# A change to a kernel

A Trainium2 kernel in raw Bass. Each change is traced through the code before it is run; then its result is given, and at the end why.

## The inputs

From the reference program:

~~~python
D_MODEL = 1024
BATCH = 1
SEQ = 256
DEPTH = 2
N_EVEN = (DEPTH + 1) // 2
N_ODD = DEPTH // 2
N_SUB = 3
RMS_EPS = 1e-6
FFN_RES = 0.5
D_FF = ((8 * D_MODEL // 3 + 127) // 128) * 128
POOL_WINDOWS = (2, 4, 8, 16)
POOL_GROUPS = len(POOL_WINDOWS)
POOL_DIM = D_MODEL // 2
POOL_GROUP_DIM = POOL_DIM // POOL_GROUPS
D_SSM = D_MODEL
SSD_HEADDIM = 64
SSD_HEADS = D_SSM // SSD_HEADDIM
SSD_GROUPS = 2
D_STATE = 128
CONV_K = 4
CONV_DIM = D_SSM + 2 * SSD_GROUPS * D_STATE
SSD_CHUNK = 128
IN_AB = POOL_DIM + D_SSM + CONV_DIM + SSD_HEADS
OUT_AB = POOL_DIM + D_SSM
MLA_HEADS = 16
QK_NOPE = 64
QK_ROPE = 32
V_DIM = 64
Q_LORA = 768
KV_LORA = 256
IN_MLA = Q_LORA + KV_LORA + QK_ROPE
ROPE_THETA = 10000.0
Q_BLOCK = 128
DEPTH_2 = 1
MEM_LEN = 256
HEAD_DIM = 64
N_HEADS = D_MODEL // HEAD_DIM
N_KV_GROUPS = 4
HEADS_PER_GROUP = N_HEADS // N_KV_GROUPS
CMP_BLOCK = 32
CMP_STRIDE = 16
SEL_BLOCK = 64
SEL_TOP_N = 16
WINDOW = 512
SEL_Q_CHUNK = 16
CONV_CH = D_MODEL
CONV_WIDTH = 31
def setup_inputs(seed=0):
    out = dict(first_inputs(seed))
    for name, value in second_inputs(seed + 1).items():
        if name != "x":
            out[name + "_2"] = value
    return out
def setup_inputs(seed=0):
    import zlib
    import numpy as np
    out = dict(_drawn_inputs(seed))
    spreads = {}
    factors = {'pool_scale': 6.117,
     'ssd_conv_b': 7.591,
     'ssd_d': 8.0,
     'ssd_norm_g': 4.305,
     'mla_q_norm_g': 8.0,
     'mla_kv_norm_g': 8.0,
     'norm_mix_g_2': 6.385,
     'conv_dw_b_2': 11.392,
     'conv_ln_g_2': 23.351,
     'conv_ln_b_2': 21.917,
     'cmp_pos_2': 3.568,
     'norm_x_g_2': 168.146,
     'norm_ffn_g_2': 11.502,
     'final_norm_g_2': 22.836}
    for name, (base, spread) in spreads.items():
        noise = np.random.default_rng([zlib.crc32(name.encode()), seed]).standard_normal(out[name].shape)
        drawn = base * np.exp(spread * noise) if base else spread * noise
        out[name] = __import__('jax').numpy.asarray(drawn.astype(out[name].dtype))
    for name, factor in factors.items():
        out[name] = (out[name] * factor).astype(out[name].dtype)
    return out
~~~

## The kernel

This version passes the check below. Parts that the changes do not touch are left out, as marked.

~~~python
from contextlib import ExitStack
import math
import numpy as np
import concourse.bass as bass
from concourse import mybir
F32 = mybir.dt.float32
F32R = mybir.dt.float32r
I32 = mybir.dt.int32
ALU = mybir.AluOpType
ACT = mybir.ActivationFunctionType
AX = mybir.AxisListType.X
P = 128
D = 1024
L = 256
QT = L // P
KT = D // P
FF = 2816
FT = FF // P
FG = FT // 2
# ... lines 20 to 32 left out
CONST = [("ident", 128), ("upper", 128), ("ssd_mask", 128), ("causal", 256), ("ones", 128), ("sel", 1),
# ... lines 34 to 43 left out
N_BLOCKS = 5 * FG * 6 + (1 + 16 + 8) + 12 + (1 + 8 + 6 + 3 + 4 + 8) + (1 + 16 + 8 + 2 + 2 + 2 + 2 + 2 + 2 + 8 + 8 + 8 + 8) \
    + (8 + 8 + 8 + 8)
BY_TILE = 368
def build(nc, a):
    n_stream = N_BLOCKS
    ctx = ExitStack()
    with ctx:
# ... lines 51 to 57 left out
            def up(self, by=1):
                self.n += by
                return by
# ... lines 61 to 84 left out
        ps = [ctx.enter_context(nc.psum_tensor(f"ps{i}", [P, 512], F32)) for i in range(8)]
# ... lines 86 to 88 left out
        def cs(name, lo=0, hi=None, rows=P):
            s, e = CST[name]
            return cst[0:rows, s + lo:(e if hi is None else s + hi)]
        def sm(name, lo=0, hi=None, rows=slice(0, P)):
            s, e = SML[name]
            return small[rows, s + lo:(e if hi is None else s + hi)]
        def ar(at, *shape, parts=slice(0, P)):
            n = int(np.prod(shape))
            assert at + n <= AW, (at, shape)
# ... lines 98 to 103 left out
        ident = cs("ident")
        V, A, T, G = Count("vector_steps"), Count("scalar_steps"), Count("tensor_steps"), Count("pool_steps")
        landed = [sem(f"block_landed{i}") for i in range(RING)]
        pair_bias = [sem(f"pair_bias_landed{i}") for i in range(3)]
        hi_done, lo_done, used = sem("block_hi_done"), sem("block_lo_done"), sem("block_used")
# ... lines 109 to 118 left out
        E, VE, TE, GE = nc.scalar, nc.vector, nc.tensor, nc.gpsimd
        blocks = {"pe": 0, "hi": 0, "lo": 0}
# ... lines 121 to 151 left out
        def _(sp):
# ... lines 153 to 156 left out
            def in_order(lo, hi):
                with sp.Fori(lo, hi) as i:
# ... lines 159 to 182 left out
        def _(pool):
            for dst, src in ((cols[:, :], a["cols"]), (cst[:, :], a["const"])):
                pool.dma_start(dst, src).then_inc(first_in.sem, first_in.up(16))
            for dst, src in ((x[:, :, :], a["x"].rearrange("(q p) d -> p q d", p=P)),
# ... lines 187 to 189 left out
                pool.dma_start(dst, src).then_inc(inputs.sem, inputs.up(16))
# ... lines 191 to 194 left out
        PRE = 4
        modp = ar(1616, MODC)
        mraw = [[ar(2128 + (2 * pair + half) * 4 * MODC, 4, MODC) for half in range(2)] for pair in range(3)]
        def mod_pair(c):
            return c % 3 if isinstance(c, int) and c < PRE else 1
        def mod_load(act, half, c, extra=0):
            if isinstance(c, int) and c < 3:
                pass
            elif isinstance(c, int) and c <= PRE:
# ... lines 204 to 210 left out
        def mod_landings(c):
            if isinstance(c, int) and c < PRE:
                return 16 * (c // 3 + 1)
            return c * 16 - 16 * (PRE - 2)
# ... lines 215 to 228 left out
        def mod_turn(pe, c, first=False):
# ... lines 230 to 232 left out
            for j in range(4):
                last = TE.matmul(ps[7][:, j:j + 1], modp[:, j * P:(j + 1) * P], cs("ones", 0, 1), start=True, stop=True)
# ... lines 235 to 248 left out
        def bias_tables():
            @block.tensor
            def _(pe):
                pe.wait_ge(V.sem, V.n)
                pe.wait_ge(G.sem, G.n)
                pe.wait_ge(inputs.sem, inputs.n)
                TE.matmul(ps[0][0:16, :], relx, oh, start=True, stop=True).then_inc(T.sem, T.up())
                for q in range(QT):
                    for n in range(N_CMP):
                        d0 = 256 + q * P - (16 * n + 31)
                        last = TE.matmul(ps[1][:, (q * 16 + n) * 16:(q * 16 + n + 1) * 16], ohd[:, d0:d0 + P],
                                         relx[0:32, :], start=True, stop=True)
                last.then_inc(T.sem, T.up())
            @block.vector
            def _(dve):
                dve.wait_ge(T.sem, T.n)
                dve.wait_ge(used, blocks["pe"])
                VE.tensor_copy(u_keep[:, :], ps[0][0:16, 0:384]).then_inc(V.sem, V.up())
                for q in range(QT):
                    VE.tensor_copy(biasc[:, q, 0:N_CMP, :],
                                     ps[1][:, q * 256:q * 256 + N_CMP * 16].rearrange("p (n h) -> p n h", h=16)).then_inc(V.sem, V.up())
        def normalize(src, dst, src_ready, landed_first=None):
            pooled = {}
            halves = (slice(0, 512), slice(512, 1024))
            for q in range(QT):
# ... lines 274 to 281 stand in the diff
                        act.wait_ge(V.sem, src_ready[q, f])
                        E.activation(dst(q)[:, fs], src(q)[:, fs], ACT.Square, scale=1.0 / 32,
                                       accum_out=st[:, 2 * q + f:2 * q + f + 1]).then_inc(A.sem, A.up())
                @block.gpsimd
                def _(pool):
                    pool.wait_ge(A.sem, A.n)
                    GE.tensor_scalar(st[:, 8 + q:9 + q], st[:, 2 * q:2 * q + 1], st[:, 2 * q + 1:2 * q + 2], EPS,
                                       ALU.add, ALU.add).then_inc(G.sem, G.up())
                    pool.wait_ge(G.sem, G.n)
                    GE.tensor_tensor(st[:, 16 + q:17 + q], st[:, 8 + q:9 + q], st[:, 60:61], ALU.pow).then_inc(G.sem, G.up())
                pooled[q] = G.n
            @block.vector
            def _(dve):
                for q in range(QT):
                    dve.wait_ge(G.sem, pooled[q])
                    for f, fs in enumerate(halves):
                        VE.tensor_scalar(dst(q)[:, fs], src(q)[:, fs], st[:, 16 + q:17 + q], None, ALU.mult).then_inc(V.sem, V.up())
                        src_ready[q, f] = V.n
        XN = AW - 2048
        first_norm = {(q, f): V.n for q in range(QT) for f in range(2)}
        for c in range(PRE):
# ... lines 303 to 327 left out
        def _(act):
            for half in range(2):
                mod_load(act, half, PRE, extra=8 * PRE)
# ... lines 331 to 333 left out
        def turn(src, n_kt, segs=None, scale=None, shift=None, kt0=0, dst=None, ready=None, done=False, mods_before=0):
            src_ready = ready or {(q, f): V.n for q in range(QT) for f in range(2)}
            if segs and segs[0] == (0, D):
                if not done:
                    normalize(src, dst, src_ready)
                src = dst
            elif segs:
                n = len(segs)
                @block.scalar
                def _(act):
                    act.wait_ge(V.sem, V.n)
                    act.wait_ge(A.sem, A.n)
                    for q in range(QT):
                        for s, (b, e) in enumerate(segs):
                            E.activation(dst(q)[:, b:e], src(q)[:, b:e], ACT.Square,
                                           accum_out=st[:, q * n + s:q * n + s + 1]).then_inc(A.sem, A.up())
                @block.vector
                def _(dve):
                    dve.wait_ge(A.sem, A.n)
                    for q in range(QT):
                        for s, (b, e) in enumerate(segs):
                            i = q * n + s
                            VE.tensor_scalar(st[:, 8 + i:9 + i], st[:, i:i + 1], 1.0 / (e - b), EPS,
                                               ALU.mult, ALU.add).then_inc(V.sem, V.up())
                @block.gpsimd
                def _(pool):
                    pool.wait_ge(V.sem, V.n)
                    GE.tensor_tensor(st[:, 16:16 + 2 * n], st[:, 8:8 + 2 * n],
                                       st[:, 60:61].to_broadcast([P, 2 * n]), ALU.pow).then_inc(G.sem, G.up())
                @block.vector
                def _(dve):
                    dve.wait_ge(G.sem, G.n)
                    for q in range(QT):
                        for s, (b, e) in enumerate(segs):
                            i = q * n + s
                            VE.tensor_scalar(dst(q)[:, b:e], src(q)[:, b:e], st[:, 16 + i:17 + i], None, ALU.mult).then_inc(V.sem, V.up())
                        for f in range(2):
                            src_ready[q, f] = V.n
                src = dst
            def pair_slot(kt):
                return (tmp if kt < 4 else act_s)[:, (kt // 2) % 2, :]
# ... lines 375 to 401 stand in the diff
                        dve.wait_ge(T.sem, turned_at[kt])
                        dve.wait_ge(A.sem, entry[1])
                        if done and kt == 0:
                            dve.wait_ge(V.sem, entry[0])
                        if scale is None:
                            VE.tensor_copy(slot, bank).then_inc(V.sem, V.up())
                        elif shift is None:
                            VE.tensor_scalar(slot, bank, scale(kt), None, ALU.mult).then_inc(V.sem, V.up())
                        else:
                            VE.tensor_scalar(slot, bank, scale(kt), shift(kt), ALU.mult, ALU.add).then_inc(V.sem, V.up())
                    emptied[kt] = V.n
                else:
                    @block.scalar
                    def _(act):
                        act.wait_ge(T.sem, turned_at[kt])
                        act.wait_ge(V.sem, entry[0])
                        if scale is None:
                            E.activation(slot, bank, ACT.Copy).then_inc(A.sem, A.up())
                        elif shift is None:
                            E.activation(slot, bank, ACT.Copy, scale=scale(kt)).then_inc(A.sem, A.up())
                        else:
                            E.activation(slot, bank, ACT.Identity, scale=scale(kt), bias=shift(kt)).then_inc(A.sem, A.up())
                    emptied[kt] = A.n
            def split_pair(kt):
                src2 = pair_slot(kt)
                hi2 = t_hi[:, kt0 + kt:kt0 + kt + 2, :].rearrange("p a b -> p (a b)")
                @block.scalar
                def _(act):
                    act.wait_ge(V.sem, emptied[kt])
                    act.wait_ge(A.sem, emptied[kt + 1])
                    E.activation(hi2, src2, ACT.Copy).then_inc(A.sem, A.up())
                hi_step[kt] = hi_step[kt + 1] = A.n
            def split_rest(kt):
                src2 = pair_slot(kt)
                hi2 = t_hi[:, kt0 + kt:kt0 + kt + 2, :].rearrange("p a b -> p (a b)")
                lo2 = t_lo[:, kt0 + kt:kt0 + kt + 2, :].rearrange("p a b -> p (a b)")
                @block.vector
                def _(dve):
# ... lines 440 to 448 stand in the diff
                if kt:
                    split_rest(kt - 2)
            split_rest(n_kt - 2)
            turned["at"] = (V.n, A.n)
            pay_splits()
        def split_T(src, kt, n):
            @block.scalar
            def _(act):
                act.wait_ge(V.sem, V.n)
                act.wait_ge(T.sem, T.n)
                act.wait_ge(used, blocks["pe"])
                E.activation(t_hi[:, kt:kt + n, :].rearrange("p a b -> p (a b)"), src, ACT.Copy).then_inc(A.sem, A.up())
            @block.vector
            def _(dve):
                dve.wait_ge(A.sem, A.n)
                VE.tensor_tensor(t_lo[:, kt:kt + n, :].rearrange("p a b -> p (a b)"), src,
                                   t_hi[:, kt:kt + n, :].rearrange("p a b -> p (a b)").bitcast(F32), ALU.subtract).then_inc(V.sem, V.up())
            for k in range(kt, kt + n):
                kt_ready[k] = (V.n, A.n)
        rows_made = [0]
        gate_diag = ar(AW - 1024, KT, P)
        def gate_start(kind):
            rows_made[0] += 1
            @block.vector
            def _(dve):
# ... lines 474 to 479 left out
                VE.tensor_tensor(gate_diag, ident.unsqueeze(1).to_broadcast([P, KT, P]),
                                 modc[:, kind[0]:kind[0] + 8].unsqueeze(2).to_broadcast([P, KT, P]),
                                 ALU.mult).then_inc(diag_made, 1)
        def gate_products(pe):
            pe.wait_ge(diag_made, rows_made[0])
            for k in range(2):
                last = TE.matmul(ps[6 + k][:, :], cs("ones"),
# ... lines 487 to 492 left out
        def triple(out, xh, xl, wh, wl, w_first, start, stop):
            for i, (xx, ww) in enumerate(((xh, wh), (xl, wh), (xh, wl))):
                lhs, rhs = (ww, xx) if w_first else (xx, ww)
                last = TE.matmul(out, lhs, rhs, start=start and i == 0, stop=stop and i == 2)
            return last
        def rows_product(n_kt, width, kt0=0, kind=None, put_off=False, chained=False, tile_of=None):
# ... lines 499 to 502 left out
            n_blk = -(-n_kt // per)
# ... lines 504 to 507 left out
            for group in groups:
                blocks["pe"] += len(group)
                @block.tensor
                def _(pe):
# ... lines 512 to 514 left out
                    for q in range(QT):
                        qs = slice(q * P, (q + 1) * P)
# ... lines 517 to 519 left out
                        for i in group:
# ... lines 521 to 523 left out
                            for j in range(min(per, n_kt - i * per)):
# ... lines 525 to 528 left out
                                for f in range(hv):
                                    ws = slice(j * width + f * 512, j * width + f * 512 + wd)
                                    last = triple(ps[q * 2 + f][:, 0:wd], t_hi[:, tile(k), qs], t_lo[:, tile(k), qs],
                                                  w_hi[:, s, ws], w_lo[:, s, ws], False, k == 0, k == n_kt - 1)
# ... lines 533 to 542 left out
                if kind is not None and group[0] == 1:
                    gate_start(kind)
                if kind is not None and group[0] == 3:
# ... lines 546 to 553 left out
        def narrow_product(n, bank):
            h = blocks["pe"]
            blocks["pe"] += 1
            s = h % RING
            fresh = turned["at"] == (V.n, A.n)
            turned["at"] = (V.n, A.n + 1) if fresh else (0, 0)
            @block.tensor
            def _(pe):
                if not fresh:
                    pe.wait_ge(V.sem, V.n)
                    pe.wait_ge(A.sem, A.n)
                pe.wait_ge(lo_done, h + 1)
                for k in range(KT):
                    if fresh:
                        pe.wait_ge(V.sem, kt_ready[k][0])
                        pe.wait_ge(A.sem, kt_ready[k][1])
                    ws = slice(k * n, (k + 1) * n)
                    last = triple(bank[0:n, 0:L], t_hi[:, k, :], t_lo[:, k, :], w_hi[:, s, ws], w_lo[:, s, ws], True,
                                  k == 0, k == KT - 1)
                last.then_inc(used, 1)
            next_split()
            @block.scalar
            def _(act):
                act.wait_ge(T.sem, T.n)
                act.wait_ge(used, blocks["pe"])
                act.wait_ge(V.sem, V.n)
                E.activation(tmp[0:n, 0, 0:L], bank[0:n, 0:L], ACT.Copy).then_inc(A.sem, A.up())
            acc_free[0] = acc_free[1] = (V.n, A.n)
# ... lines 582 to 593 left out
        def narrow_turn(n, bank):
            @block.tensor
            def _(pe):
                pe.wait_ge(A.sem, A.n)
                for q in range(QT):
                    last = TE.transpose(bank[:, q * n:(q + 1) * n], tmp[0:n, 0, q * P:(q + 1) * P], ident[0:n, 0:n])
                last.then_inc(T.sem, T.up())
        def columns_product(n_tiles, evac, chained=False):
            fresh = turned["at"] == (V.n, A.n)
            for pair in range(n_tiles // 2):
# ... lines 604 to 611 left out
                            if pair >= 2 or chained:
                                pe.wait_ge(V.sem, bank_free[pair % 2][0])
                                pe.wait_ge(A.sem, bank_free[pair % 2][1])
                            elif not fresh:
                                pe.wait_ge(V.sem, V.n)
                                pe.wait_ge(A.sem, A.n)
                        pe.wait_ge(lo_done, h + 1)
                        wv_hi = w_hi[:, s, :].rearrange("p (k c) -> p k c", c=P)
                        wv_lo = w_lo[:, s, :].rearrange("p (k c) -> p k c", c=P)
                        for k in range(KT):
                            if pair == 0 and half == 0 and fresh:
                                pe.wait_ge(V.sem, kt_ready[k][0])
                                pe.wait_ge(A.sem, kt_ready[k][1])
                            last = triple(bank[:, half * L:(half + 1) * L], t_hi[:, k, :], t_lo[:, k, :],
                                          wv_hi[:, k, :], wv_lo[:, k, :], True, k == 0, k == KT - 1)
                        last.then_inc(used, 1)
                    if half == 0:
                        next_split()
                at_v, at_a = V.n, A.n
# ... lines 631 to 645 stand in the diff
            A0, V0 = A.n, V.n
            fresh = turned["at"] == (V.n, A.n)
            def slot(j):
                return (h0 + j) % RING
            def pe_body(pe, i, first, last_body, mod):
                for t in range(2):
                    for which in range(2):
                        j = 2 * t + which
                        pe.wait_ge(lo_done, h0 + j + 1 + RING * i)
                        if which == 0 and not (first and call == 0):
                            pe.wait_ge(gated, hb + 2 * i + (t - 1))
                        wh = w_hi[:, slot(j), :].rearrange("p (k c) -> p k c", c=P)
                        wl = w_lo[:, slot(j), :].rearrange("p (k c) -> p k c", c=P)
                        for k in range(KT):
                            if first and j == 0 and fresh:
                                pe.wait_ge(V.sem, kt_ready[k][0])
                                pe.wait_ge(A.sem, kt_ready[k][1])
                            last = triple(ps[4 + t][:, which * L:(which + 1) * L], t_hi[:, k, :], t_lo[:, k, :],
                                          wh[:, k, :], wl[:, k, :], True, k == 0, k == KT - 1)
                        last.then_inc(used, 1)
                        if last_body and t == 0 and which == 0 and residual is not None:
                            gate_products(pe)
                if last_body:
                    for q in range(QT):
                        qs = slice(q * P, (q + 1) * P)
                        for t in range(2):
# ... lines 672 to 675 left out
                            for f in range(2):
                                fs = slice(f * 512, (f + 1) * 512)
                                last = triple(ps[2 * q + f][:, :], g_hi[:, t, qs], g_lo[:, t, qs],
                                              w_hi[:, slot(j), fs], w_lo[:, slot(j), fs], False, False, t == 1)
                            if q == 1:
                                last.then_inc(used, 1)
                        if q == 0:
                            last.then_inc(T.sem, T.up())
                            acc_step[0] = T.n
                            if mod is not None:
                                if residual is not None:
# ... lines 687 to 689 left out
                for t in range(2):
# ... lines 691 to 693 left out
                    for q in range(QT):
                        qs = slice(q * P, (q + 1) * P)
                        for f in range(2):
                            fs = slice(f * 512, (f + 1) * 512)
                            last = triple(ps[2 * q + f][:, :], g_hi[:, t, qs], g_lo[:, t, qs],
                                          w_hi[:, slot(j), fs], w_lo[:, slot(j), fs], False,
                                          first and t == 0, last_body and t == 1)
                    last.then_inc(used, 1)
                    if t == 0 and mod is not None:
                        mod_turn(pe, mod)
            def hi_next(act, i, j, static):
# ... lines 705 to 710 left out
                s = slot(j)
# ... lines 712 to 714 left out
            def lo_next(dve, i, j, static):
# ... lines 716 to 721 left out
                s = slot(j)
# ... lines 723 to 725 left out
            def act_body(act, i, static, mod, more):
                for t in range(2):
                    hi_next(act, i, 2 * t, static)
                    if t == 0 and static and i == FG - 1 and residual is not None:
                        gate_keep(act, residual)
# ... lines 731 to 735 left out
                    if mod is not None and more:
                        mod_load(act, t, mod + 1)
                if not (static and i == FG - 1):
                    hi_next(act, i, 4, static)
                    hi_next(act, i, 5, static)
            def dve_body(dve, i, static, mod):
                for t in range(2):
                    if mod is not None:
                        mod_products(dve, mod, range(4 * t, 4 * t + 2))
                    lo_next(dve, i, 2 * t, static)
                    if mod is not None:
# ... lines 747 to 754 left out
                late = static and i == FG - 1
                if not late:
                    lo_next(dve, i, 4, static)
                if mod is not None:
# ... lines 759 to 761 left out
            def emit(lo, hi, mod_of):
                loop = hi - lo > 1
                @block.tensor
                def _(pe):
                    if lo == 0 and not fresh:
                        pe.wait_ge(V.sem, V0)
                        pe.wait_ge(A.sem, A0)
                    if loop:
                        with pe.Fori(lo, hi) as i:
                            pe_body(pe, i, False, False, mod_of(i))
                    else:
                        pe_body(pe, lo, lo == 0, lo == FG - 1, mod_of(lo))
                @block.scalar
                def _(act):
                    if loop:
                        with act.Fori(lo, hi) as i:
                            act_body(act, i, False, mod_of(i), True)
                    else:
                        m = mod_of(lo)
                        act_body(act, lo, True, m, m is not None and lo + 1 < n_mod)
                @block.vector
                def _(dve):
                    if loop:
                        with dve.Fori(lo, hi) as i:
                            dve_body(dve, i, False, mod_of(i))
                    else:
                        dve_body(dve, lo, True, mod_of(lo))
            def with_mod(i):
                return i + mod0
            def no_mod(i):
                return None
            if n_mod:
                blocks["hi"] = h0 + RING
                emit(0, 1, with_mod)
                if n_mod == FG:
                    emit(1, FG - 1, with_mod)
                    if residual is not None:
                        gate_start(residual)
                    emit(FG - 1, FG, with_mod)
                else:
                    emit(1, n_mod - 1, with_mod)
                    emit(n_mod - 1, n_mod, with_mod)
                    for i in range(n_mod, FG):
                        if i == FG - 1 and residual is not None:
                            gate_start(residual)
                        emit(i, i + 1, no_mod)
            else:
                emit(0, 1, no_mod)
                emit(1, FG - 1, no_mod)
                if residual is not None:
                    gate_start(residual)
                emit(FG - 1, FG, no_mod)
# ... lines 814 to 819 stand in the diff
            for q in range(QT):
                @block.vector
                def _(dve):
                    if q == 0:
                        dve.wait_ge(T.sem, acc_step[0])
                        dve.wait_ge(A.sem, A.n)
                    else:
                        dve.wait_ge(T.sem, T.n)
                        dve.wait_ge(used, blocks["pe"])
                    product = (tmp if q == 0 else act_s)
                    if kind is not None:
                        dve.wait_ge(row_kept, rows_made[0])
                        for f in range(2):
                            VE.tensor_tensor(product[:, f, :], ps[2 * q + f][:, :], grow[:, f * 512:(f + 1) * 512],
                                               ALU.mult).then_inc(V.sem, V.up())
                    for f in range(2):
                        fs = slice(f * 512, (f + 1) * 512)
                        if kind is not None:
                            dve.wait_ge(V.sem, V.n - 1)
# ... lines 839 to 842 left out
        def norm_x(gain, mods=None, ready=None, mods_before=0):
            if mods is not None:
# ... lines 845 to 853 left out
                turn(lambda q: x[:, q, :], KT, [(0, D)], lambda k: sg[:, k:k + 1], lambda k: modc[:, sh + k:sh + k + 1],
                     dst=lambda q: ar(XN, QT, D)[:, q, :], ready=ready or dict(x_ready), done=ready is not None,
                     mods_before=mods_before)
            else:
                turn(lambda q: x[:, q, :], KT, [(0, D)], lambda k: gain(k, 1), None,
                     dst=lambda q: ar(XN, QT, D)[:, q, :], ready=dict(x_ready))
        def mod_at(layer, which):
            return layer * 72 + which * 8
        owed[0] = RING - 2
        norm_x(lambda k, n: col("norm_g", k, n), (mod_at(0, 0), mod_at(0, 1)), ready=first_norm, mods_before=PRE)
        ffn(0, FG, PRE, (mod_at(0, 2), 0.5))
        norm_x(lambda k, n: col("norm_g", 8 + k, n), (mod_at(0, 3), mod_at(0, 4)), mods_before=PRE + FG)
        xb = ar(0, 12, 259)
        xc = ar(3108, 12, L)
        up = ar(6180, 4, 272)
        zt = ar(7268, QT, D)
        xdt, xde = ar(0, QT, D), ar(2048, D)
        xs = ar(9316, QT, D)
        ys = ar(11364, QT, D)
        btok = ar(13412, 2, P)
        s0 = 13668
        dtr, dtm, dte, dtu, dtv, adt, acs, eacs = (ar(s0 + 32 * k, QT, 16) for k in range(8))
        flat = {id(v): ar(s0 + 32 * k, 32) for k, v in enumerate((dtr, dtm, dte, dtu, dtv, adt, acs, eacs))}
        alog, dend = ar(s0 + 256, 16), ar(s0 + 272, 16)
        decay = ar(13960, 2, 512)
        state = ar(14984, D)
        narrow_product(16, ps[0])
        @block.gpsimd
        def _(pool):
            pool.wait_ge(T.sem, T.n)
            pool.wait_ge(used, blocks["pe"])
            GE.memset(xb[:, :, 0:3], 0.0).then_inc(G.sem, G.up())
            GE.memset(up[:, :, 0:16], 0.0).then_inc(G.sem, G.up())
        def step_sizes():
            narrow_turn(16, ps[7])
            @block.vector
            def _(dve):
                dve.wait_ge(T.sem, T.n)
                dve.wait_ge(used, blocks["pe"])
                for q in range(QT):
                    VE.tensor_tensor(dtr[:, q, :], ps[7][:, q * 16:(q + 1) * 16], rowv[:, 0:16], ALU.add).then_inc(V.sem, V.up())
                dve.wait_ge(V.sem, V.n)
                VE.tensor_scalar(dtu, dtr, -1.0, None, ALU.mult).then_inc(V.sem, V.up())
                VE.tensor_scalar(dtm, dtr, 0.0, None, ALU.max).then_inc(V.sem, V.up())
                dve.wait_ge(V.sem, V.n)
                VE.tensor_tensor(dtu, dtu, dtr, ALU.min).then_inc(V.sem, V.up())
            @block.scalar
            def _(act):
                act.wait_ge(V.sem, V.n)
# ... lines 903 to 992 left out
        rows_product(KT, D, chained=True, put_off=True)
# ... lines 994 to 1001 left out
        def _(pe):
            pe.wait_ge(V.sem, V.n)
            for c in range(QT):
                TE.matmul(ps[7][:, c * 16:(c + 1) * 16], cs("upper"), adt[:, c, :], start=True, stop=True)
            TE.matmul(ps[7][:, 32:48], cs("ones"), adt[:, 0, :], start=True, stop=True).then_inc(T.sem, T.up())
            for g in range(4):
                if g == 0:
                    pe.wait_ge(small_in.sem, small_in.n)
                TE.matmul(ps[4 + g // 2][:, (g % 2) * L:(g % 2 + 1) * L], sm("pool_w", g * P, (g + 1) * P),
# ... lines 1011 to 1024 left out
        for n in range(5):
# ... lines 1026 to 1029 left out
            def _(pe):
# ... lines 1031 to 1035 left out
                for k in range(tiles):
                    last = TE.transpose(bank[:, k * P:(k + 1) * P], xc[:, t0 + k, q * P:(q + 1) * P], ident)
# ... lines 1038 to 1074 left out
        def _(pe):
            pe.wait_ge(A.sem, A.n)
            for c in range(QT):
                for g in range(2):
                    last = TE.matmul(ps[6][:, (2 * c + g) * P:(2 * c + g + 1) * P], xc[:, 8 + g, c * P:(c + 1) * P],
                                     xc[:, 10 + g, c * P:(c + 1) * P], start=True, stop=True)
            pe.wait_ge(V.sem, V.n)
            for g in range(2):
                last = TE.matmul(ps[4 + g][:, :], btok[:, g, :], xde[:, g * 512:(g + 1) * 512], start=True, stop=True)
# ... lines 1084 to 1095 left out
        def sums_on_all_rows(n):
            @block.tensor
            def _(pe):
                pe.wait_ge(V.sem, less_at.get(n - 2, state_at))
                for h in range(4):
                    last = TE.matmul(ps[6 + n % 2][:, h * P:(h + 1) * P],
# ... lines 1102 to 1122 left out
        for n in range(-1, 8):
# ... lines 1124 to 1127 left out
            if n < 0:
                @block.tensor
                def _(pe):
                    for g_ in range(2):
                        last = TE.matmul(ps[4 + g_][:, :], xc[:, 10 + g_, P:2 * P], state[:, g_ * 512:(g_ + 1) * 512],
# ... lines 1133 to 1144 left out
            def _(pe):
                pe.wait_ge(V.sem, decay_at[n])
                for h in range(4):
                    hh = 4 * quad + h
                    last = TE.matmul(ps[2 * c + g][:, (hh % 8) * 64:(hh % 8 + 1) * 64],
# ... lines 1150 to 1186 left out
                                   zt[:, 1, g * 512:(g + 1) * 512], ALU.mult).then_inc(V.sem, V.up())
        turn(lambda q: ys[:, q, :], KT, [(0, 512), (512, 1024)], lambda k: col("ssd_norm", k), None,
             dst=lambda q: xs[:, q, :])
        mod_first(PRE + FG)
        between = [0]
        def left_over():
            between[0] += 1
            if between[0] in (4, 5, 6, 7):
                @block.vector
                def _(dve):
                    mod_products(dve, PRE + FG, range(2 * between[0] - 8, 2 * between[0] - 6))
            if between[0] == 9:
                @block.tensor
                def _(pe):
                    pe.wait_ge(row_kept, rows_made[0])
                    mod_turn(pe, PRE + FG)
                @block.vector
                def _(dve):
                    mod_add(dve, PRE + FG)
# ... lines 1206 to 1216 stand in the diff
            at = [0]
            for kts in spans:
                at.append(at[-1] + P * len(kts))
            width = at[-1]
            prep_done, prep_free, exp_done, sc_free, pt_done, pt_evac, out_done = {}, {}, {}, {}, {}, {}, {}
            s_used, pv_done = {}, {}
            start = (V.n, A.n)
            for step in range(n + 3):
                h = step
                if prepare is not None and h < n:
                    prepare(h, prep_done, prep_free, start)
                h = step - 1
                if 0 <= h < n:
                    bank = ps[2 + h % 2]
                    sl = act_s[:, h % 2, 0:width]
                    nm, sums = st[:, 20 + 4 * (h % 2):22 + 4 * (h % 2)], st[:, 32 + 2 * (h % 4):34 + 2 * (h % 4)]
                    @block.tensor
                    def _(pe):
                        pe.wait_ge(V.sem, sc_free.get(h - 2, start[0]))
                        pe.wait_ge(A.sem, prep_done.get(h, start[1]))
                        for q, kts in enumerate(spans):
                            steps = scores(h, q, kts)
                            for i, (lhs, rhs) in enumerate(steps):
                                last = TE.matmul(bank[:, at[q]:at[q + 1]], lhs, rhs, start=i == 0,
# ... lines 1241 to 1244 left out
                    def _(dve):
                        dve.wait_ge(T.sem, prep_free[h])
                        if bias is None:
# ... lines 1248 to 1253 left out
                        else:
                            for q, (lo, hi, b) in enumerate(bias(h)):
                                VE.tensor_tensor_reduce(out=sl[:, lo:hi], in0=bank[:, lo:hi], in1=b, scale=-scale,
# ... lines 1257 to 1260 left out
                    def _(act):
                        act.wait_ge(V.sem, V.n)
                        for q in range(QT):
                            E.activation(sl[:, at[q]:at[q + 1]], sl[:, at[q]:at[q + 1]], ACT.Exp,
                                         scale=1.0 if bias is None else -1.0,
# ... lines 1266 to 1268 left out
                if 0 <= h < n:
# ... lines 1270 to 1272 left out
                    def _(pe):
                        pe.wait_ge(A.sem, exp_done[h])
                        pe.wait_ge(A.sem, pt_evac.get(h - 2, 0))
                        for k in range(width // P):
                            last = TE.transpose(pbank[:, k * P:(k + 1) * P], sl[:, k * P:(k + 1) * P], ident)
# ... lines 1278 to 1285 left out
                if 0 <= h < n:
# ... lines 1287 to 1289 left out
                    def _(pe):
                        pe.wait_ge(A.sem, pt_evac[h])
                        pe.wait_ge(V.sem, out_done.get(h - 2, start[0]))
                        for q, kts in enumerate(spans):
                            for i, kt in enumerate(kts):
                                c = at[q] + i * P
                                last = TE.matmul(obank[:, q * dv:(q + 1) * dv], tmp[:, h % 2, c:c + P], values(h, kt),
# ... lines 1297 to 1305 left out
        norm_x(lambda k, n: col("norm_g", 32 + k, n), (mod_at(1, 3), mod_at(1, 4)))
# ... lines 1307 to 1317 left out
        narrow_product(32, ps[4])
# ... lines 1319 to 1354 left out
        def rope(dve, dst, src, q, heads, out1, out2):
# ... lines 1356 to 1358 left out
            x1, x2 = src[:, :, 0:16], src[:, :, 16:32]
# ... lines 1360 to 1367 left out
        rows_product(KT, D, put_off=True)
# ... lines 1369 to 1388 left out
        rows_product(6, D, put_off=True)
# ... lines 1390 to 1403 left out
        for part in range(2):
            rows_product(2, D, kt0=6, chained=True, put_off=True)
            def keep_kv(q):
                for f in range(2):
                    src = ps[2 * q + f][:, :].rearrange("p (h d) -> p h d", d=P)
# ... lines 1409 to 1411 left out
                    E.activation(k3[:, h0:h0 + 4, 0:64], src[:, :, 0:64], ACT.Copy).then_inc(A.sem, A.up())
                    E.activation(v3[:, h0:h0 + 4, :], src[:, :, 64:128], ACT.Copy).then_inc(A.sem, A.up())
            keep_rows(keep_kv)
        def mla_prepare(h, done, free, start):
            bank = ps[h % 2]
            @block.tensor
            def _(pe):
                pe.wait_ge(V.sem, start[0])
                pe.wait_ge(A.sem, done.get(h - 2, start[1]))
                for i, src in enumerate((qm, kf)):
                    for q in range(QT):
                        last = TE.transpose(bank[0:96, (2 * i + q) * P:(2 * i + q + 1) * P],
                                            src[:, q, h * 96:(h + 1) * 96], ident)
                last.then_inc(T.sem, T.up())
            @block.scalar
            def _(act):
# ... lines 1428 to 1431 left out
                done[h] = A.n
# ... lines 1433 to 1444 left out
        rows_product(KT, D, kind=(mod_at(1, 5), 1.0), put_off=True)
        add_residual((mod_at(1, 5), 1.0))
        norm_x(lambda k, n: col("norm_g", 40 + k, n), (mod_at(1, 6), mod_at(1, 7)))
        ffn(3, 0, 0, (mod_at(1, 8), 0.5))
# ... lines 1449 to 1478 left out
                                                  in1=grow[:, fs], op0=ALU.mult, op1=ALU.mult).then_inc(V.sem, V.up())
                        x_ready[q, f] = V.n
        norm_rows("g_first")
        norm_x(lambda k, n: col("mix", k, n))
        qT = ar(0, KT, L)
        kd = [ar(2048, 4, L), ar(3072, 4, L)]
        vd = [ar(4096, QT, L), ar(4608, QT, L)]
        gattn = ar(5120, KT, L)
        cin = ar(7168, KT, 286)
        cv = ar(9456, KT, L)
        gconv = ar(11504, KT, L)
        cmp_in = [ar(13552, 4, L), ar(14576, 4, L)]
        gates = ar(15600, QT, 48)
        TAPS = 2
        kcmp = ar(15700, 64)
        scale64 = 1.0 / math.sqrt(64.0)
        zc = ar(15764, 64)
        coef = ar(15828, QT, 16)
        cm, csum = ar(15860, QT, 16), ar(15892, QT, 16)
        pc_t = ar(13552, 4, L)
        bias_of = [ar(at, 2, L) for at in (14576, 15088, 15952)]
        vcmp = grow[:, :].rearrange("p (g n) -> p g n", g=4)
        narrow_product(48, ps[0])
        @block.gpsimd
        def _(pool):
            pool.wait_ge(T.sem, T.n)
            pool.wait_ge(used, blocks["pe"])
            pool.wait_ge(V.sem, V.n)
            GE.memset(cin[:, :, 0:30], 0.0).then_inc(G.sem, G.up())
            GE.memset(grow[:, :], 0.0).then_inc(G.sem, G.up())
        kcmp_at = [0]
        cin_step = {}
        cin_at = V.n
        pending = [(pair, lo, min(31, lo + TAPS)) for pair in range(KT // 2) for lo in range(0, 31, TAPS)]
        def next_taps():
            if pending and 2 * pending[0][0] + 1 in cin_step:
                taps(*pending.pop(0))
        meanwhile.append(next_taps)
        def evac_conv(pair, bank):
            s = act_s[:, pair % 2, 0:L]
            @block.scalar
            def _(act):
                act.wait_ge(T.sem, T.n)
                act.wait_ge(used, blocks["pe"])
                act.wait_ge(V.sem, cin_step.get(pair - 2, cin_at))
# ... lines 1524 to 1537 left out
        def taps(pair, lo, hi):
            @block.vector
            def _(dve):
                dve.wait_ge(G.sem, G.n)
                for k in range(lo, hi):
# ... lines 1543 to 1559 left out
        def evac_cmp_in(pair, bank):
# ... lines 1561 to 1563 left out
            def _(act):
                act.wait_ge(T.sem, T.n)
                act.wait_ge(used, blocks["pe"])
                for half in range(2):
                    src = b3[64 * half:64 * half + 64]
                    E.activation(dst[0:64, half:4:2, :], src, ACT.Copy).then_inc(A.sem, A.up())
                    E.activation(dst[64:128, half:4:2, 0:L - 1], src[:, :, 1:L], ACT.Copy).then_inc(A.sem, A.up())
# ... lines 1571 to 1599 left out
        for kind in range(2):
            src, zk = cmp_in[kind], zc_of[kind]
            @block.tensor
            def _(pe):
                pe.wait_ge(A.sem, cmp_in_at)
                for lp in range(16):
                    w = sm("w1", (kind * 16 + lp) * 64, (kind * 16 + lp + 1) * 64)
                    TE.matmul(cmp_z[kind][0:64, 0:60], w, src[:, :, 2 * lp:2 * lp + 16 * (N_CMP - 1) + 1:16],
                              start=lp == 0, stop=lp == 15)
                for lp in range(16):
                    w = sm("w1", (kind * 16 + lp) * 64, (kind * 16 + lp + 1) * 64)
                    last = TE.matmul(cmp_pos[kind][0:64, 0:1], w, sm("pos", kind * 16 + lp, kind * 16 + lp + 1),
# ... lines 1612 to 1636 left out
        def _(pe):
            for kind in range(2):
# ... lines 1639 to 1641 left out
                if kind == 0:
                    TE.matmul(cmp_o[0][0:64, 0:60], w, zk[0:64, 0:60], start=True, stop=True).then_inc(T.sem, T.up())
                else:
                    for g in range(4):
                        last = TE.matmul(cmp_o[1][0:N_CMP, g * 64:(g + 1) * 64], zk[0:64, g * N_CMP:(g + 1) * N_CMP], w,
# ... lines 1647 to 1714 left out
        def _(pe):
            pe.wait_ge(A.sem, kcmp_at[0])
            for q in range(QT):
                for h in range(HEADS):
                    b = 64 * (h % 2)
                    c = q * 256 + (h // 2) * 32
                    last = TE.matmul(ps[4 + h % 2][:, c:c + N_CMP], qT[b:b + 64, h // 2, q * P:(q + 1) * P],
# ... lines 1722 to 1773 left out
        def _(pe):
            pe.wait_ge(V.sem, probs_at)
            for q in range(QT):
                for g in range(4):
                    last = TE.transpose(ps[6 + q][:, g * P:(g + 1) * P], act_s[:, q, g * P:(g + 1) * P], ident)
# ... lines 1779 to 1795 left out
        def pass_scores(n):
# ... lines 1797 to 1799 left out
            def _(pe):
# ... lines 1801 to 1805 left out
                for q, (lo, hi) in enumerate(in_q):
                    last = TE.matmul(ps[2 + n % 2][:, lo:hi], qT[b:b + 64, pr, q * P:(q + 1) * P],
                                     kd[br][b:b + 64, h // 4, 0:hi - lo], start=True, stop=True)
# ... lines 1809 to 1812 left out
            def _(dve):
# ... lines 1814 to 1816 left out
                for q, (lo, hi) in enumerate(in_q):
                    bias = bias_of[pr % 3][:, h % 2, L - (hi - lo):L]
                    VE.tensor_tensor_reduce(out=act_s[:, n % 2, lo:hi], in0=ps[2 + n % 2][:, lo:hi], in1=bias, scale=-1.0,
# ... lines 1820 to 1824 left out
            def _(act):
                act.wait_ge(V.sem, sc_read[n])
                for q, (lo, hi) in enumerate(in_q):
                    E.activation(act_s[:, n % 2, lo:hi], act_s[:, n % 2, lo:hi], ACT.Exp, scale=-1.0,
# ... lines 1829 to 1837 left out
        def pass_scale(n):
# ... lines 1839 to 1842 left out
            def _(dve):
# ... lines 1844 to 1848 left out
                for q, (lo, hi) in enumerate(in_q):
                    VE.tensor_scalar(act_s[:, n % 2, lo:hi], act_s[:, n % 2, lo:hi], rinv[:, q:q + 1], None,
                                       ALU.mult).then_inc(V.sem, V.up())
            scaled[n] = V.n
        def pass_turn(n):
            @block.tensor
            def _(pe):
                pe.wait_ge(V.sem, scaled[n])
                pe.wait_ge(A.sem, pt_kept.get(n - 2, pc_at))
                for k in range(3):
                    last = TE.transpose(ps[4 + n % 2][:, k * P:(k + 1) * P], act_s[:, n % 2, k * P:(k + 1) * P], ident)
# ... lines 1860 to 1866 left out
        def pass_values(n):
# ... lines 1868 to 1871 left out
            def _(pe):
                if n % 4 == 0:
                    pe.wait_ge(A.sem, o_kept.get(pr - 2, pc_at))
                    TE.matmul(bank[:, 0:L], vcmp[:, g, (pr % 2) * P:(pr % 2 + 1) * P], pc_t[:, g, :], start=True, stop=False)
                pe.wait_ge(A.sem, pt_kept[n])
                for kt in (1, 0):
                    last = TE.matmul(bank[rows, kt * P:L], vd[br][:, kt, g * 64:(g + 1) * 64],
# ... lines 1879 to 1905 left out
        assert fill_at[0] == 32 and not fill_todo and not lo_todo
        while pending:
            next_taps()
        def channel_sums(src, bank):
            @block.tensor
            def _(pe):
                pe.wait_ge(V.sem, V.n)
                pe.wait_ge(A.sem, A.n)
                for k in range(KT):
                    last = TE.matmul(bank[:, 0:L], cs("ones"), src[:, k, :], start=k == 0, stop=k == KT - 1)
# ... lines 1916 to 2035 left out
        rows_product(KT, D, put_off=True, tile_of=out_tile)
# ... lines 2037 to 2049 left out
        rows_product(KT, D, put_off=True)
# ... lines 2051 to 2063 left out
        rows_product(KT, D, put_off=True)
        add_residual(None)
        norm_x(lambda k, n: col("nffn", k, n))
        ffn(4, 0, 0, None)
# ... lines 2068 to 2093 left out
def pack_stream(i):
# ... lines 2095 to 2115 left out
    assert out.shape[0] == N_BLOCKS, (out.shape, N_BLOCKS)
# ... lines 2117 to 2140 left out
def constants():
# ... lines 2142 to 2145 left out
    seen = np.zeros((P, QT, 16), bool)
# ... lines 2147 to 2150 left out
    c = {
        "ident": p == j, "upper": p <= j, "ssd_mask": np.where(p <= j, 0, NEG),
# ... lines 2153 to 2189 left out
~~~

## The check

Each version is built for the chip and then run in the instruction-level simulator with its race detector on. The run must end, and the outputs must be finite and agree with the reference within bounds. A version can fail by a data race, a semaphore race, a deadlock, NaN or inf, wrong values, a read of memory that it has not written, or a refusal by the build. The simulator fills memory that was never written with NaN and refuses most reads of bytes that still belong to an earlier tile.

## Change 1, to the kernel above

~~~diff
--- before.py
+++ after.py
@@ -274,8 +274,6 @@
                 @block.scalar
                 def _(act):
                     act.wait_ge(A.sem, A.n)
-                    act.wait_ge(T.sem, T.n)
-                    act.wait_ge(used, blocks["pe"])
                     if landed_first is not None:
                         act.wait_ge(landed_first.sem, landed_first.n)
                     for f, fs in enumerate(halves):
@@ -375,27 +373,24 @@
             entry = (V.n, A.n)
             emptied = {}
             hi_step, turned_at = {}, {}
-            def bank_of(kt):
-                return ps[4 + kt] if kt < 4 else ps[6 + kt % 2]
-            def transpose_tile(kt):
+            assert n_kt == KT
+            def in_bank(kt):
+                return ps[4 + kt // 2][:, (kt % 2) * L:(kt % 2 + 1) * L]
+            def transpose_tile(kt, qs):
                 @block.tensor
                 def _(pe):
-                    if kt == 0:
+                    if kt == 0 and qs[0] == 0:
                         pe.wait_ge(A.sem, entry[1])
-                    if mods_before and kt == 3:
+                    if mods_before and kt == 6 and qs[0] == 0:
                         pe.wait_ge(mod_added, mods_before)
-                    prior = kt - 2
-                    if kt >= 4 and prior % 2 == 0:
-                        pe.wait_ge(V.sem, emptied[prior])
-                    if kt >= 4 and prior % 2 == 1:
-                        pe.wait_ge(A.sem, emptied[prior])
-                    for q in range(QT):
+                    for q in qs:
                         pe.wait_ge(V.sem, src_ready[q, kt // 4])
-                        last = TE.transpose(bank_of(kt)[:, q * P:(q + 1) * P], src(q)[:, kt * P:(kt + 1) * P], ident)
-                    last.then_inc(T.sem, T.up())
+                        last = TE.transpose(in_bank(kt)[:, q * P:(q + 1) * P], src(q)[:, kt * P:(kt + 1) * P], ident)
+                    if qs[-1] == QT - 1:
+                        last.then_inc(T.sem, T.up())
                 turned_at[kt] = T.n
             def empty_tile(kt):
-                bank, slot = bank_of(kt)[:, 0:L], pair_slot(kt)[:, (kt % 2) * L:(kt % 2 + 1) * L]
+                bank, slot = in_bank(kt), pair_slot(kt)[:, (kt % 2) * L:(kt % 2 + 1) * L]
                 if kt % 2 == 0:
                     @block.vector
                     def _(dve):
@@ -440,9 +435,13 @@
                     dve.wait_ge(A.sem, hi_step[kt])
                     VE.tensor_tensor(lo2, src2, hi2.bitcast(F32), ALU.subtract).then_inc(V.sem, V.up())
                 kt_ready[kt0 + kt] = kt_ready[kt0 + kt + 1] = (V.n, hi_step[kt])
+            by_tokens = src_ready[0, 0] != src_ready[1, 0]
+            if by_tokens:
+                for kt in range(n_kt):
+                    transpose_tile(kt, (0,))
             for kt in range(0, n_kt, 2):
-                transpose_tile(kt)
-                transpose_tile(kt + 1)
+                for k in (kt, kt + 1):
+                    transpose_tile(k, (1,) if by_tokens else (0, 1))
                 empty_tile(kt)
                 empty_tile(kt + 1)
                 split_pair(kt)
@@ -631,15 +630,16 @@
                 evac(pair, bank)
                 bank_free[pair % 2] = (V.n if V.n > at_v else 0, A.n if A.n > at_a else 0)
                 next_split()
-        def mod_first(c):
+        def mod_first(c, place_free=False):
             @block.scalar
             def _(act):
-                act.wait_ge(V.sem, V.n)
-                act.wait_ge(T.sem, T.n)
-                act.wait_ge(used, blocks["pe"])
+                if not place_free:
+                    act.wait_ge(V.sem, V.n)
+                    act.wait_ge(T.sem, T.n)
+                    act.wait_ge(used, blocks["pe"])
                 for half in range(2):
                     mod_load(act, half, c)
-        def ffn(call, n_mod, mod0, residual):
+        def ffn(call, n_mod, mod0, residual, next_mod=None):
             h0 = blocks["pe"]
             assert blocks["hi"] == h0 + RING
             hb = 2 * FG * call
@@ -814,6 +814,8 @@
             blocks["pe"] = h0 + FG * RING
             blocks["hi"] = min(n_stream, h0 + FG * RING + RING - 2)
             owed[0] = 2
+            if next_mod is not None:
+                mod_first(next_mod, place_free=True)
             add_residual(residual)
         acc_step = {}
         def add_residual(kind):
@@ -1206,11 +1208,10 @@
         meanwhile.append(left_over)
         rows_product(12, D, kind=(mod_at(0, 5), 1.0), put_off=True)
         meanwhile.clear()
+        mod_first(PRE + FG + 1, place_free=True)
         add_residual((mod_at(0, 5), 1.0))
-        mod_first(PRE + FG + 1)
         norm_x(lambda k, n: col("norm_g", 16 + k, n), (mod_at(0, 6), mod_at(0, 7)))
-        ffn(1, FG, PRE + FG + 1, (mod_at(0, 8), 0.5))
-        mod_first(PRE + 2 * FG + 1)
+        ffn(1, FG, PRE + FG + 1, (mod_at(0, 8), 0.5), next_mod=PRE + 2 * FG + 1)
         norm_x(lambda k, n: col("norm_g", 24 + k, n), (mod_at(1, 0), mod_at(1, 1)))
         ffn(2, N_MOD - PRE - 2 * FG - 1, PRE + 2 * FG + 1, (mod_at(1, 2), 0.5))
         def attention(n, spans, dk, scores, values, dv, out, scale, bias, prepare=None, v0=0):
~~~

### Trace

1. Hunks in order.
- `normalize`: the scalar block loses `act.wait_ge(T.sem, T.n)` and `act.wait_ge(used, blocks["pe"])`. It writes `dst(q)` and `st`.
- `turn`: the bank map goes from `ps[4 + kt] if kt < 4 else ps[6 + kt % 2]` to `ps[4 + kt // 2]`, half `kt % 2`. `transpose_tile` takes `qs`, the waits on `emptied` go, and the `mod_added` wait moves from kt 3 to kt 6. `empty_tile` reads the half-bank.
- The driver of `turn`: `by_tokens` sends all q 0 transposes first and then q 1 tile by tile.
- `mod_first`: `place_free` skips three ACT waits. `ffn` gains `next_mod`.
- The tail of `ffn` calls `mod_first(next_mod, place_free=True)` before `add_residual`.
- Call sites: `mod_first(PRE + FG + 1, ...)` moves ahead of `add_residual`, and the load of `PRE + 2 * FG + 1` moves into `ffn(1, ...)`.

2. Removed waits in `normalize`. Can the Square write `dst(q)` while PE still reads those bytes? `dst` is the arena from `XN = AW - 2048`, and `gate_diag` at `AW - 1024` is its second half. The Square for (q, f) still has `act.wait_ge(V.sem, src_ready[q, f])`. After `add_residual`, the x_ready step of q 0 comes from a DVE block that waited `dve.wait_ge(T.sem, acc_step[0])`; q 1 waited `T.n` and `used`. The Trainium skill's TensorE page has MATMULs complete in program order, so earlier PE reads of the arena are finished. `gate_products` precedes the q 0 increment, and DVE also waits `row_kept`. This closes for the residual-fed calls. The first call uses `first_norm`; whether `bias_tables` has operands there lies in lines left out.

3. Counts in `transpose_tile`. With `by_tokens`, trip kt 0 has qs (0,): PE waits A at entry, then `src_ready[0, 0]`, and writes ps[4] columns 0..127. `qs[-1] == QT - 1` is false, so there is no increment and `turned_at[0]` holds the old T.n. Eight such tiles run. The second pass, qs (1,), writes columns 128..255 of the tile's half-bank, increments T, and overwrites `turned_at[kt]` before `empty_tile` uses it. With T at t0, kt 0 gives t0+1, kt 3 gives t0+4 and kt 7 gives t0+8. Without `by_tokens`, both q are written and the increment comes once. The counts agree.

4. Space in the banks: kt 0 and 1 go to ps[4], 2 and 3 to ps[5], 4 and 5 to ps[6], 6 and 7 to ps[7]. Each half is 256 fp32, so two fill the 2 KiB bank exactly. Eight tiles have eight places, so the removed waits on `emptied` are not needed for the bytes. `assert n_kt == KT` holds for the printed calls, all with KT = 8.

5. Does ps[7] still belong to the modulation? `mod_turn` writes ps[7], and DVE adds from it. ps[7] is now first touched at kt 6 with q 0, exactly where `mods_before and kt == 6 and qs[0] == 0` waits, in either driver order. Could this early wait deadlock, now ahead of the second pass? The `ffn` mod work is emitted on DVE before `add_residual` and the empties, so no later transpose is needed for it. The first call's mod blocks are left out. Nothing printed makes a cycle.

6. `pair_slot` reuse: kt 4 moves to `act_s`, as before. The DVE empties still wait `entry[1]`, and the ACT empties `entry[0]`. No change to the slots.

7. Moved loads. With FG = 11, `mod_first(16, ...)` and `mod_first(27, ...)` use pair 1, arena 6224..10319 (MODC = 512 by the four 128-column slices). Can the DMA land while DVE still reads the previous mod there? The ordering would be in `mod_load`, whose later lines are left out; the loop's `mod_load(act, t, mod + 1)` shows the same replacement being done in `act_body`. Mod 15 was already loaded into the same pair after the full wait, and `ffn` puts no arena tile there in the printed lines. `act_body` at the last trip has `more` false, so 27 is not loaded twice. No failure is shown.

8. Now the two readers of one bank. Even tiles go to DVE:
`dve.wait_ge(T.sem, turned_at[kt])`, then a read of `in_bank(kt)`.
Odd tiles go to ACT:
`act.wait_ge(T.sem, turned_at[kt])` and `act.wait_ge(V.sem, entry[0])`.
For the first pair, DVE reads ps[4] columns 0..255 after t0+1, and ACT reads ps[4] columns 256..511 after t0+2. ACT waits only on `entry[0]`, the V count before any empty, so it does not wait for DVE's read of kt 0. DVE waits only on `entry[1]`. Both operands span 128 partitions, hence every quadrant.

9. Do disjoint columns excuse it? The Trainium skill's PSUM page says two different engines on one bank and 32-partition quadrant at once raise `PSUM_COLLISION`, read against read and disjoint columns included, with wrong data for the readers. It asks for semaphores by bank and quadrant, not by address. The old map had kt 0 in ps[4] and kt 1 in ps[5], later 6 and 7, so the two engines were in different banks.

10. There is also PE against DVE. The increment of kt 0 releases DVE to read ps[4]. PE's next instructions are the transposes of kt 1 into ps[4] columns 256 on. The only wait between is `pe.wait_ge(V.sem, src_ready[q, kt // 4])`, and for kt 1 that is the value already met at kt 0. No line makes PE wait for `emptied[0]`, and none makes DVE wait for kt 1.

11. The middle trip, kt 4 and 5 in ps[6]: if by then PE has run ahead, the write overlap vanishes, but the DVE and ACT reads stay unordered with each other. ACT does `split_pair(2)` before its read of kt 5, which waits `emptied` of kt 2 and 3, not of kt 4. The last trip, kt 6 and 7 in ps[7], is alike. In all four pairs nothing orders the readers.

12. Alternatives. The bytes are disjoint, so a detector that compares bytes alone would find nothing and the values would be right. Operands are legal: fp32 transposes, 128-column outputs inside one bank, reads from PSUM by DVE and ACT. No new name is read before its write.

13. Weighing. Counts, slots and moved waits close on the printed lines, apart from what `mod_load` and the first blocks hide. The fault that stands is the sharing of ps[4] to ps[7] by PE, DVE and ACT with no order between them, first met in the first `turn` at kt 0 and 1. The forecast is a PSUM bank conflict; the doubt is whether the check judges by bank or by bytes.

Verdict before the run: it fails with a data race (chance of passing: 43 in 100).

### Result

The version failed with a data race.

~~~text
PsumBankConflict: PSUM bank conflict (core 0): DVE READ(ps4) and the earlier PE WRITE(ps4) both use PSUM bank 4, partitions 0-31, and nothing orders them: the earlier instruction is PE instruction #57 and engine DVE is only synchronized with PE instructions through #56.
Prior Instruction I-557 :  PE Matmult wait:S[vector_steps]>=6 out=[dt.float32@ps4_set+384:[[512, 128], [1, 128]]] in=[dt.float32@cst_set:[[913, 128], [1, 128]], dt.float32@arena_set+15568:[[16464, 128], [1, 128]]] start_tensor_calc=True stop_tensor_calc=True is_transpose=True tile_size=(128, 128) tile_position=(0, 0)  update:S[tensor_steps]++1
Current Instruction I-563 : DVE TensorScalarPtr wait:S[vector_steps]>=8 out=[dt.float32@tmp_set:[[1024, 128], [1, 256]]] in=[dt.float32@ps4_set:[[512, 128], [1, 256]], dt.float32@sg_set:[[8, 128], [1, 1]], dt.float32@modc_set:[[144, 128], [1, 1]]] op0=AluOpType.mult reverse0=False op1=AluOpType.add reverse1=False apply_transpose=False is_tensor_scalar_addr=False is_scalar_tensor_tensor=False is_tensor_tensor_scan=False negate_second_output=False  update:S[vector_steps]++1
~~~

## Trying a fix

Steps 10 and 8 found this fault. PE #57 writes `ps4_set+384`, the second-token half of kt 1; DVE I-563 empties columns 0 to 255 and is synchronized only through #56. DVE needs `turned_at[kt + 1]`; ACT needs `emptied[kt - 1]`, in all four pairs.

~~~diff
--- before.py
+++ after.py
@@ -395,5 +395,5 @@
                     @block.vector
                     def _(dve):
-                        dve.wait_ge(T.sem, turned_at[kt])
+                        dve.wait_ge(T.sem, turned_at[kt + 1])
                         dve.wait_ge(A.sem, entry[1])
                         if done and kt == 0:
@@ -410,5 +410,5 @@
                     def _(act):
                         act.wait_ge(T.sem, turned_at[kt])
-                        act.wait_ge(V.sem, entry[0])
+                        act.wait_ge(V.sem, emptied[kt - 1])
                         if scale is None:
                             E.activation(slot, bank, ACT.Copy).then_inc(A.sem, A.up())
~~~

Both tiles of a bank are now written before DVE reads, and ACT reads only after DVE has finished. `turned_at[kt + 1]` and `emptied[kt - 1]` are set before use, and `emptied[kt - 1]` exceeds `entry[0]`. PE waits for no empty of this turn on printed lines, so no cycle appears. The banks and the token-first order stay. The moved modulation loads, which rest on left-out parts of `mod_load`, were hidden behind this early stop and remain the main doubt. Chance of passing: 72 in 100.

The patched version passed the check.

The run confirms that ordering both pairings lets the version pass, with the half-bank map and the token-first order kept; it was not run on a chip. The patch cures the fault. It gives up the overlap of a pair's DVE empty with PE's `kt + 1` transpose and with the ACT empty. The ACT hunk was not tested alone. The moved loads, a doubt that rested on left-out parts of `mod_load`, passed in the simulator.

## Why change 1 failed

The deciding rule is in the message and the Trainium skill's PSUM page: two engines on one bank and quadrant collide even at disjoint columns. Before the change, `ps[4 + kt]` and then `ps[6 + kt % 2]` kept the two tiles of a pair in different banks. A run on a chip would go wrong when the accesses overlap: error 1004 and mostly wrong data for a colliding reader (not run).

The trace in hindsight. The forecast was right. Step 10 decided it: PE's kt 1 transpose against DVE's read of kt 0. Steps 8 and 9 lead with DVE against ACT reads, also unordered but not the reported pair; the patched version orders those too.

Step 8, "DVE waits only on `entry[1]`", is false: besides T, with `done` and kt 0 it also waits V for `entry[0]`, the printed >= 8.

Step 10, "columns 256 on", is false for this call, where the q 0 transposes likely ran first: the reported write starts at column 384.

Step 13's doubt is settled: for two different engines in PSUM the checker judges by bank and partitions, not by bytes. Steps 2, 5 and 7 rested partly on left-out lines. The patched version keeps the moved loads, so a simulator run accepts them.

To carry over. When a change packs two tiles into one PSUM bank, check that any two accesses to the bank by different engines that share a 32-partition quadrant are ordered, a read against a read included; disjoint columns do not help.
